# Hybrid sliding-window attention and gated linear attention block with gated output

A Trainium2 kernel in raw Bass, and a series of changes to it. Each change is traced through the code, then its result is given.

The kernel works through 4096 rows in 32 blocks of 128, in two phases that each run one instruction stream per engine. In the first phase `steps` drives a software pipeline: step `t` projects block `t` into `proj[u]` while the attention and gated-linear-attention work of block `b = t - 1` reads `proj[1 - u]`, and the split normalized rows and branch outputs leave through `hts` and `ots`. In the second phase `stepsb` reloads them, applies gates, the two branch projections, the output projection and the final norm. Several buffers are doubled by parity `u`, and matmul results pass through eight PSUM banks. The steps are ordered by queue order and by counting semaphores, most of whose awaited values are formulas in `t`, `b`, `h` and `u`.

## The inputs

The reference program's inputs, by name, type and shape:

~~~text
x: float32 [1, 4096, 1024]
positions: int32 [1, 4096]
g_in: float32 [1, 1024]
w_in: float32 [1, 1024, 4880]
w_alpha_up: float32 [1, 16, 256]
b_alpha: float32 [1, 256]
attn_sinks: float32 [1, 8]
g_gla_norm: float32 [1, 512]
w_out_a: float32 [1, 512, 1024]
w_out_b: float32 [1, 512, 1024]
w_o: float32 [1, 1024, 1024]
g_final: float32 [1024]
~~~

## The kernel

This version passes the check below. Parts that the changes do not touch are left out, as marked.

~~~python
from contextlib import ExitStack
import numpy as np
import concourse.bass as bass
from concourse import mybir
ALU = mybir.AluOpType
ACT = mybir.ActivationFunctionType
AX = mybir.AxisListType
F32 = mybir.dt.float32
F16 = mybir.dt.float16
I32 = mybir.dt.int32
U32 = mybir.dt.uint32
RMAX = bass.bass_isa.ReduceOp.max
P = 128
D = 1024
KT = D // P
SEQ = 4096
NBLK = SEQ // P
HEADS, KVH, HD = 8, 2, 64
GRP = HEADS // KVH
HALF = HD // 8
THETA = 500000.0
BH, BK, BV = 4, 64, 128
RANK = 16
CH = 64
EPS = 1e-6
NEG = -1e30
BIG_ARG = 40.0
MAGIC = 12582912.0
ROPE_OPS = 18
QC, KC, VC, ZAC = 0, 512, 640, 768
QBC, KBC, VBC, ZBC, ALC = 1280, 1536, 1792, 2304, 2816
NA = ALC + RANK
CHUNKS = [(c, min(c + 512, NA)) for c in range(0, NA, 512)]
NCH = len(CHUNKS)
GATE0 = NCH
OUTA, OUTB = GATE0 + 4, GATE0 + 5
WO0 = GATE0 + 6
NW = WO0 + 2
def two_pi_parts():
# ... lines 40 to 46 left out
    return parts + [float(np.float32(rest))]
def need(eng, sem, n):
    if isinstance(n, int) and n <= 0:
        return
    eng.wait_ge(sem, n)
def hybrid_block(nc, x, positions, g_in, w_in, w_alpha_up, b_alpha, attn_sinks, g_gla_norm,
                 w_out_a, w_out_b, w_o, g_final, out):
    with ExitStack() as ctx:
        def sb(name, shape, dt=F32, stack=ctx):
            return stack.enter_context(nc.sbuf_tensor(name, shape, dt))
        def sem(name):
            return ctx.enter_context(nc.semaphore(name))
        bank = [ctx.enter_context(nc.psum_tensor(f"bank{i}", [P, 512], F32)) for i in range(8)]
        hts = nc.dram_tensor("hts", [NBLK, P, 2 * KT * P], F16, kind="Internal").ap()
        ots = nc.dram_tensor("ots", [NBLK, P, 2 * KT * P], F16, kind="Internal").ap()
# ... lines 62 to 88 left out
        def gla_gain(n):
            return [ggla[:, k:k + 1] for k in range(BH)] if n == OUTB else None
# ... lines 91 to 107 left out
        def shaped(tile, n):
            k, w = chunk_source(n).shape[1:]
            return tile[:, 0:k * w].rearrange("p (k n) -> p k n", k=k)
        class Prep:
# ... lines 112 to 114 left out
            def load(self, sp, n):
                need(sp, s_wlo, n - 1)
                sp.dma_start(shaped(self.stage[n % 2], n), chunk_source(n)).then_inc(s_raw[n % 2], 16)
            def raw_here(self, eng, n):
                eng.wait_ge(s_raw[n % 2], 16 * (n // 2 + 1))
            def gain(self, act, n):
                gains = prep_gains(n)
# ... lines 122 to 139 left out
            def scales(self, dve, n):
                c = slice(n, n + 1)
                dve.wait_ge(s_wall, n + 1)
                dve.tensor_scalar(wpow[:, c], wall[:, c], 1e-30, None, ALU.max).then_inc(s_wsm, 1)
                dve.wait_ge(s_wsm, 4 * n + 1)
                dve.tensor_scalar(wpow[:, c].bitcast(U32), wpow[:, c].bitcast(U32), 0x7F800000, None,
                                  ALU.bitwise_and).then_inc(s_wsm, 1)
                dve.wait_ge(s_wsm, 4 * n + 2)
                dve.tensor_scalar(wscale[:, c], wpow[:, c], 2.0 ** -10, None, ALU.mult).then_inc(s_wsm, 1)
                dve.wait_ge(s_wsm, 4 * n + 3)
                dve.reciprocal(winv[:, c], wscale[:, c]).then_inc(s_wsm, 1)
            def split_hi(self, act, n):
                act.wait_ge(s_wsm, 4 * n + 4)
# ... lines 153 to 165 left out
            def on_scalar(self, act):
                for n in range(self.lo, self.hi + 1):
                    if n < self.hi:
                        self.gain(act, n)
                    if n > self.lo:
                        self.split_hi(act, n - 1)
            def on_vector(self, dve):
                for n in range(self.lo, self.hi + 1):
                    if n < self.hi:
                        self.maximum(dve, n)
                    if n > self.lo:
                        self.split_lo(dve, n - 1)
                    if n < self.hi:
                        self.scales(dve, n)
# ... lines 180 to 185 left out
        def rsqrt_table(act, s_v, n, s_t, k, v, ln, y):
            need(act, s_v, n)
            act.activation(ln, v, ACT.Ln).then_inc(s_t, 1)
            need(act, s_t, k + 1)
            act.activation(y, ln, ACT.Exp, scale=-0.5).then_inc(s_t, 1)
# ... lines 191 to 199 left out
        with ExitStack() as actx:
            def sa(name, shape, dt=F32):
                return sb(name, shape, dt, actx)
# ... lines 203 to 243 left out
            att = sa("att", [P, BH, P])
            state = sa("state", [P, 2, 2, BV])
            og = sa("og", [P, BH, BV])
            o16 = sa("o16", [P, 2, D], F16)
            oT = sa("oT", [P, 2, KT, P], F16)
            tri = sa("tri", [P, P])
            triT = sa("triT", [P, P])
            triN = sa("triN", [P, P])
            cosT = sa("cosT", [P, NBLK, HALF])
            sinT = sa("sinT", [P, NBLK, HALF])
            rt = sa("rt", [P, 4, HEADS + KVH, HALF])
            sinks = sa("sinks", [P, HEADS])
# ... lines 256 to 261 left out
            es = sa("es", [P, HEADS])
            rsum = sa("rsum", [P, HEADS])
            den = sa("den", [P, HEADS])
            rden = sa("rden", [P, HEADS])
            ss4 = sa("ss4", [P, BH])
            var4 = sa("var4", [P, BH])
            ln4 = sa("ln4", [P, BH])
            y4 = sa("y4", [P, BH])
            nt4 = sa("nt4", [P, BH])
            r4 = sa("r4", [P, BH])
            omax = sa("omax", [P, 2])
            oinv = sa("oinv", [P, 2])
            opow = sa("opow", [P, 2])
            tick = sa("tick", [P, 2])
            ang = brn[:, 0:256]
            pos_i = arena[:, 1, 1024:1024 + NBLK].bitcast(I32)
            pos_f = arena[:, 1, 1056:1056 + NBLK]
            s_x = [sem("x_even"), sem("x_odd")]
            s_xss = sem("x_square_sum")
            s_xv = sem("x_var")
            s_xt = sem("x_rsqrt_table")
            s_xn = sem("x_rsqrt_newton")
            s_x16 = sem("x_split")
            s_xtr = sem("x_transposed")
            s_hT = sem("hT_copied")
            s_hst = [sem("hT_stored_even"), sem("hT_stored_odd")]
            s_pj = sem("projected")
            s_evA = sem("evac_by_scalar")
            s_evD = sem("evac_by_vector")
            s_vb = sem("v_kept")
            s_rm = sem("rope_products")
            s_rp = sem("roped")
# ... lines 294 to 336 left out
            s_gat = sem("branches_gated")
            s_om = sem("out_maxima")
            s_o16 = sem("out_split")
            s_otr = sem("out_transposed")
            s_oT = sem("oT_copied")
            s_ost = sem("oT_stored")
            s_rope = sem("rotary_angles")
            s_trig = sem("rotary_tables")
            s_zero = sem("cleared")
            def dest_a(n):
                a, b = CHUNKS[n]
                return wh[:, :, a:b], wl[:, :, a:b]
            prep = Prep(0, NCH, [arena[:, 0, :], arena[:, 1, :]], dest_a)
            def steps(eng, step, lead=0):
                step(0, 0, 0)
                step(1, 0, 1)
                with eng.Fori(0, (NBLK - 4) // 2) as i:
                    for u in range(2):
                        step(i * 2 + (2 + u), i + 1, u)
                for t in range(NBLK - 2, NBLK + 2):
                    step(t, t // 2, t % 2)
            def known(t):
                return isinstance(t, int)
            def has_front(t):
                return not known(t) or t < NBLK
            def has_xprep(t):
                return not known(t) or t + 1 < NBLK
            def has_back(t):
                return not known(t) or 1 <= t <= NBLK
            def has_turn(t):
                return not known(t) or 2 <= t <= NBLK + 1
            block = actx.enter_context(nc.Block())
            @block.sync
            def _(sp):
# ... lines 371 to 381 left out
                prep.load(sp, 0)
                sp.wait_ge(s_trig, 2)
                for n in range(1, NCH):
                    prep.load(sp, n)
                def step(t, h, u):
                    if not known(t) or t + 2 < NBLK:
                        load_x(t + 2, h + 1, u)
                    if has_xprep(t):
                        need(sp, s_hT, (t + 2) * 2)
                        sp.dma_start(hts[bass.ds(t + 1, 1)].rearrange("a p n -> (a p) n"),
                                     hT[1 - u][:, :, :, :].rearrange("p a k t -> p (a k t)")
                                     ).then_inc(s_hst[1 - u], 16)
                    if has_turn(t):
                        need(sp, s_oT, (t - 1) * 2)
                        sp.dma_start(ots[bass.ds(t - 2, 1)].rearrange("a p n -> (a p) n"),
                                     oT[:, :, :, :].rearrange("p a k t -> p (a k t)")
                                     ).then_inc(s_ost, 16)
                sp.wait_ge(s_hT, 2)
                sp.dma_start(hts[0], hT[0][:, :, :, :].rearrange("p a k t -> p (a k t)")).then_inc(s_hst[0], 16)
                steps(sp, step)
                for s, n in ((s_hst[0], NBLK // 2), (s_hst[1], NBLK // 2), (s_ost, NBLK)):
                    sp.wait_ge(s, 16 * n)
            @block.gpsimd
            def _(pool):
# ... lines 406 to 411 left out
                for m in (ident, ident16):
                    pool.affine_select(out=m[:, :], in_=m[:, :], compare_op=ALU.not_equal, fill=1.0, base=0,
                                       pattern=[[-1, P]], channel_multiplier=1).then_inc(s_msk, 1)
                for m, op, sign in ((tri, ALU.is_ge, 1), (triT, ALU.is_ge, -1), (triN, ALU.is_gt, 1)):
                    pool.affine_select(out=m[:, :], in_=m[:, :], compare_op=op, fill=0.0, base=0,
                                       pattern=[[-sign, P]], channel_multiplier=sign).then_inc(s_msk, 1)
                pool.memset(q1[:, :, :, :], 0.0).then_inc(s_zero, 1)
                pool.memset(q5[:, :, :, :], 0.0).then_inc(s_zero, 1)
                pool.memset(state[:, :, :, :], 0.0).then_inc(s_zero, 1)
                pool.memset(att[:, :, :], 0.0).then_inc(s_zero, 1)
                pool.memset(carry[:, :, :], 0.0).then_inc(s_zero, 1)
                pool.memset(seg[:, :, :], 1.0).then_inc(s_zero, 1)
                pool.wait_ge(s_zero, 6)
                pool.memset(seg[:, :, 0:1], 0.0).then_inc(s_zero, 1)
                prep.on_gpsimd(pool)
                def step(t, h, u):
                    if not has_back(t):
                        return
                    b, pr = t - 1, proj[1 - u]
                    pool.wait_ge(s_evA, t * 3)
                    pool.wait_ge(s_evD, t * 3)
                    need(pool, s_pvo, b)
                    pool.wait_ge(s_trig, 2)
                    qk = pr[:, 0:VC].rearrange("p (h d) -> p h d", d=HD)
                    x1, x2 = qk[:, :, 0:HALF], qk[:, :, HALF:2 * HALF]
                    c = cosT[:, bass.ds(b, 1), :].broadcast_to([P, HEADS + KVH, HALF])
                    s = sinT[:, bass.ds(b, 1), :].broadcast_to([P, HEADS + KVH, HALF])
                    for n, (a, f) in enumerate(((x1, c), (x2, s), (x2, c), (x1, s))):
                        pool.tensor_tensor(rt[:, n], a, f, ALU.mult).then_inc(s_rm, 1)
                    pool.tensor_copy(vbuf[1 - u][:, :], pr[:, VC:VC + P]).then_inc(s_vb, 1)
                    need(pool, s_rm, t * 4)
                    pool.tensor_tensor(x1, rt[:, 0], rt[:, 1], ALU.subtract).then_inc(s_rp, 1)
                    pool.tensor_tensor(x2, rt[:, 2], rt[:, 3], ALU.add).then_inc(s_rp, 1)
                    need(pool, s_sle, t)
                    pool.tensor_tensor(sil[:, 0:512], sil[:, 0:512], pr[:, ZAC:ZAC + 512], ALU.mult).then_inc(s_sl, 1)
                    pool.tensor_tensor(sil[:, 512:], sil[:, 512:], pr[:, ZBC:ZBC + 512], ALU.mult).then_inc(s_sl, 1)
                steps(pool, step)
            @block.scalar
            def _(act):
                def x_squares(n, h, u):
                    need(act, s_x[u], 16 * h + 16)
                    act.activation(junk[:, :], xin[u][:, :], ACT.Square, accum_out=ss[:, :]).then_inc(s_xss, 1)
                def x_table(n):
                    rsqrt_table(act, s_xv, n + 1, s_xt, n * 2, var[:, :], lnv[:, :], y0[:, :])
# ... lines 456 to 468 left out
                        src = bank[0][:, :].rearrange("p (g j d) -> p g j d", g=KVH, j=GRP)
                        dst = proj[u][:, 0:512].rearrange("p (j g d) -> p g j d", g=KVH, j=GRP)
                        for g in range(KVH):
                            last = act.activation(dst[:, g], src[:, g], ACT.Copy, scale=wscale[:, 0:1])
                    else:
                        last = act.activation(proj[u][:, a:b], bank[0][:, 0:b - a], ACT.Copy,
                                              scale=wscale[:, c:c + 1])
                    last.then_inc(s_evA, 1)
                act.wait_ge(s_rope, 2 + 2 * ROPE_OPS + 3)
                act.activation(sinT[:, :, :].rearrange("p n i -> p (n i)"), ang, ACT.Sin).then_inc(s_trig, 1)
                act.activation(cosT[:, :, :].rearrange("p n i -> p (n i)"), brn[:, 256:512],
                               ACT.Sin).then_inc(s_trig, 1)
                x_squares(0, 0, 0)
                x_table(0)
                act.wait_ge(s_const, 16 * 6)
                prep.on_scalar(act)
                x_evac(0, 0, 0)
                def step(t, h, u):
                    b, pr = t - 1, proj[1 - u]
                    back = has_back(t)
                    if has_xprep(t):
                        x_squares(t + 1, h + u, 1 - u)
                        x_table(t + 1)
                    if has_front(t):
                        evac(t, u, 0)
                    if back:
# ... lines 495 to 517 left out
                        for hd in range(HEADS):
                            act.activation(scs[:, hd, :], scs[:, hd, :], ACT.Exp, bias=nm[:, hd:hd + 1],
                                           scale=HD ** -0.5, accum_out=rsum[:, hd:hd + 1]).then_inc(s_ex, 1)
                        need(act, s_dif, b * 4 + 4)
                        need(act, s_gq, b * 8)
# ... lines 523 to 538 left out
                    if back:
                        need(act, s_kt, t)
                        act.activation(k2[:, :, :].rearrange("p a t -> p (a t)"), bank[4][:, 0:256],
                                       ACT.Copy).then_inc(s_k2, 1)
                    if has_xprep(t):
                        x_evac(t + 1, h + u, 1 - u)
                    if back:
                        need(act, s_go, t)
                        act.activation(og[:, :, :].rearrange("p h v -> p (h v)"), bank[5][:, :],
                                       ACT.Copy).then_inc(s_og, 1)
                        need(act, s_og, t)
                        for hd in range(BH):
                            act.activation(junk[:, hd * BV:(hd + 1) * BV], og[:, hd, :], ACT.Square,
                                           accum_out=ss4[:, hd:hd + 1]).then_inc(s_gss, 1)
                        rsqrt_table(act, s_gv, t, s_gt, b * 2, var4[:, :], ln4[:, :], y4[:, :])
                steps(act, step)
            @block.tensor
            def _(pe):
                def turn16(tile, s_in, n_in):
                    need(pe, s_in, n_in)
                    for a in range(2):
                        dst = bank[2 + a][:, :].bitcast(F16)
                        for k in range(KT):
                            last = pe.transpose(dst[:, k * P:(k + 1) * P], tile[:, a, k * P:(k + 1) * P],
                                                ident16[:, :])
                    return last
                def chunk(t, u, c):
# ... lines 566 to 581 left out
                    last.then_inc(s_pj, 1)
                def qk_turn(t, b, pr):
                    need(pe, s_rp, t * 2)
                    need(pe, s_k2, b)
# ... lines 586 to 589 left out
                    pe.transpose(bank[5][:, 0:P], pr[:, KC:KC + P], ident[:, :])
                    pe.transpose(bank[5][0:RANK, P:2 * P], pr[:, ALC:NA], ident[:, :]).then_inc(s_t1, 1)
                    need(pe, s_st, b * 4)
                    for j in range(4):
# ... lines 594 to 644 left out
                def values(t, b, u):
# ... lines 646 to 661 left out
                    last.then_inc(s_kt, 1)
                def gla_out(t, b, pr):
                    need(pe, s_am, t)
                    need(pe, s_st, b * 4)
# ... lines 666 to 679 left out
                    last.then_inc(s_inc, 1)
                pe.wait_ge(s_msk, 5)
                turn16(x16, s_x16, 2).then_inc(s_xtr, 1)
                def step(t, h, u):
                    b, pr = t - 1, proj[1 - u]
                    front, back = has_front(t), has_back(t)
                    if front:
                        chunk(t, u, 0)
                    if back:
                        if known(t) and b == 0:
                            pe.wait_ge(s_const, 16 * 6)
                            pe.wait_ge(s_zero, 7)
                        qk_turn(t, b, pr)
                    if front:
                        chunk(t, u, 1)
                    if back:
                        logits(t, b)
                        if known(t) and b == 0:
                            scores0(t)
                        else:
                            scores(t, b, u)
                    if front:
                        chunk(t, u, 2)
                    if has_turn(t):
                        need(pe, s_zs, min(t, NBLK) * 2 if known(t) else t * 2)
                        need(pe, s_oT, (t - 2) * 2)
                        turn16(o16, s_o16, (t - 1) * 4).then_inc(s_otr, 1)
                    if front:
                        chunk(t, u, 3)
                    if back:
                        probs_turn(t, b)
                        gla_scores(t, b)
                    if front:
                        chunk(t, u, 4)
                    if back:
                        values(t, b, u)
                    if has_xprep(t):
                        if has_turn(t):
                            need(pe, s_oT, (t - 1) * 2)
                        elif back:
                            need(pe, s_zs, t * 2)
                        else:
                            need(pe, s_hT, 2)
                        turn16(x16, s_x16, (t + 2) * 2).then_inc(s_xtr, 1)
                    if front:
                        chunk(t, u, 5)
                    if back:
                        gla_out(t, b, pr)
                steps(pe, step)
            @block.vector
            def _(dve):
# ... lines 731 to 747 left out
                for _ in range(2):
# ... lines 749 to 752 left out
                    link(dve.tensor_scalar(n1, n0, 2.0 ** -11, MAGIC, ALU.mult, ALU.add))
                    link(dve.tensor_scalar(n1, n1, MAGIC, None, ALU.subtract))
                    link(dve.scalar_tensor_tensor(n0, n1, -2.0 ** 11, n0, ALU.mult, ALU.add))
                    link(dve.tensor_scalar(n0, n0, MAGIC, None, ALU.add))
                    link(dve.tensor_scalar(n0, n0, MAGIC, None, ALU.subtract))
                    for c in (c1, c2, c3):
                        for n, w in ((n2, 2.0 ** 22), (n1, 2.0 ** 11), (n0, 1.0)):
# ... lines 760 to 765 left out
                def x_start(n):
                    rsqrt_start(dve, s_xss, n + 1, s_xv, ss[:, :], var[:, :], D)
                def x_split(n, u):
                    rsqrt_newton(dve, s_xt, n * 2, s_xn, n * 4, var[:, :], y0[:, :], nt[:, 0:1], rstd[:, :])
                    need(dve, s_xn, n * 4 + 4)
                    need(dve, s_xtr, n)
                    dve.tensor_scalar(x16[:, 0], xin[u][:, :], rstd[:, 0:1], None, ALU.mult).then_inc(s_x16, 1)
                    need(dve, s_x16, n * 2 + 1)
                    dve.scalar_tensor_tensor(x16[:, 1], xin[u][:, :], rstd[:, 0:1], x16[:, 0], ALU.mult,
                                             ALU.subtract).then_inc(s_x16, 1)
                def evac(t, u, c):
                    a, b = CHUNKS[c]
                    dve.wait_ge(s_pj, t * NCH + (c + 1))
                    if c == 1:
                        need(dve, s_inc, t - 1)
                        need(dve, s_gat, t - 1)
                    dve.tensor_scalar(proj[u][:, a:b], bank[1][:, 0:b - a], wscale[:, c:c + 1], None,
                                      ALU.mult).then_inc(s_evD, 1)
                dve.memset(tick[:, :], 0.0)
                x_start(0)
                x_split(0, 0)
                prep.on_vector(dve)
                def wait_carrier():
                    dve.tensor_copy(tick[:, 0:1], tick[:, 1:2])
                def softmax_shift(t, b, first):
                    for g in range(KVH):
                        hs = slice(g * GRP, (g + 1) * GRP)
                        if first:
                            dve.memset(scs[:, hs, :], NEG).then_inc(s_pv0, 1)
                        need(dve, s_pv0, t * 2 - 1 + g)
                        need(dve, s_sc, b * 4 + 1 + 2 * g)
                        wait_carrier()
                        dve.copy_predicated(scs[:, hs, :],
                                            tri[:, :].bitcast(U32).unsqueeze(1).broadcast_to([P, GRP, P]),
                                            bank[(4, 6)[g]][:, :].rearrange("p (h k) -> p h k", h=GRP)
                                            ).then_inc(s_sel, 1)
                        need(dve, s_sel, b * 2 + 1 + g)
                        dve.tensor_reduce(mx[:, hs], scs[:, hs, :], AX.X, ALU.max).then_inc(s_mx, 1)
                    need(dve, s_mx, t * 2)
                    dve.scalar_tensor_tensor(mm[:, :], mx[:, :], HD ** -0.5, sinks[:, :], ALU.mult,
                                             ALU.max).then_inc(s_sm, 1)
                    need(dve, s_sm, b * 3 + 1)
                    dve.tensor_scalar(nm[:, :], mm[:, :], -1.0, None, ALU.mult).then_inc(s_sm, 1)
                    dve.tensor_tensor(dsk[:, :], sinks[:, :], mm[:, :], ALU.subtract).then_inc(s_sm, 1)
                def gate_sums(t, b):
# ... lines 811 to 851 left out
                def probs_mask(t, b):
                    need(dve, s_pvo, b)
                    for g in range(KVH):
                        hs = slice(g * GRP, (g + 1) * GRP)
                        need(dve, s_pt, b * 2 + 1 + g)
                        src = bank[(4, 6)[g]][:, :].rearrange("p (h k) -> p h k", h=GRP)
                        for dst, m in ((ptc, triT), (ptp, triN)):
                            dve.tensor_tensor(dst[:, hs, :], src, m[:, :].unsqueeze(1).broadcast_to([P, GRP, P]),
                                              ALU.mult).then_inc(s_ptm, 1)
                def step(t, h, u):
# ... lines 862 to 866 left out
                    if back:
                        if first:
                            dve.wait_ge(s_zero, 7)
                            dve.wait_ge(s_msk, 5)
                        dve.wait_ge(s_evA, t * 3)
                        dve.wait_ge(s_evD, t * 3)
                        need(dve, s_gat, b)
                        for n, c in enumerate((ZAC, ZBC)):
                            dve.tensor_scalar(sil[:, n * 512:(n + 1) * 512], pr[:, c:c + 512], -1.0, BIG_ARG,
                                              ALU.mult, ALU.min).then_inc(s_slm, 1)
                        need(dve, s_t1, b * 3 + 2)
# ... lines 878 to 880 left out
                        for n, c in enumerate((ZAC, ZBC)):
                            dve.scalar_tensor_tensor(sil[:, n * 512:(n + 1) * 512], pr[:, c:c + 512], -1.0,
                                                     sil[:, n * 512:(n + 1) * 512], ALU.mult,
                                                     ALU.max).then_inc(s_sll, 1)
# ... lines 885 to 888 left out
                    if back:
                        need(dve, s_z, t)
                        for p in range(2):
                            dve.tensor_scalar(zs[:, p * P:(p + 1) * P], bank[2][:, p * P:(p + 1) * P],
                                              bal[:, p:p + 1], None, ALU.add).then_inc(s_zs, 1)
                        need(dve, s_zs, t * 2)
                        dve.tensor_scalar(sp_, zs, -1.0, BIG_ARG, ALU.mult, ALU.min).then_inc(s_spm, 1)
                        softmax_shift(t, b, first)
                        gate_sums(t, b)
                        gla_factors(t, b)
                        need(dve, s_es, t)
                        need(dve, s_ex, t * 8)
                        dve.tensor_tensor(den[:, :], rsum[:, :], es[:, :], ALU.add).then_inc(s_den, 1)
                        need(dve, s_den, b * 2 + 1)
                        dve.reciprocal(rden[:, :], den[:, :]).then_inc(s_den, 1)
                        probs_mask(t, b)
                        need(dve, s_at, t)
                        wait_carrier()
                        dve.copy_predicated(att[:, :, :],
                                            triT[:, :].bitcast(U32).unsqueeze(1).broadcast_to([P, BH, P]),
                                            bank[5][:, :].rearrange("p (h t) -> p h t", h=BH)).then_inc(s_am, 1)
                    if front:
                        evac(t, u, 3)
                    if back:
                        need(dve, s_pvo, t)
                        need(dve, s_den, t * 2)
                        dve.tensor_tensor(brn[:, 0:512].rearrange("p (h d) -> p h d", h=HEADS),
                                          bank[7][:, :].rearrange("p (h d) -> p h d", h=HEADS),
                                          rden[:, :].unsqueeze(2).broadcast_to([P, HEADS, HD]),
                                          ALU.mult).then_inc(s_br, 1)
                    if front:
                        evac(t, u, 5)
                    if back:
                        need(dve, s_inc, t)
                        for p in range(2):
                            for hh in range(2):
                                r = slice(hh * BK, (hh + 1) * BK)
                                dve.scalar_tensor_tensor(
                                    state[r, p, hh, :], state[r, p, hh, :],
                                    e3[r, p * P + P - 1:p * P + P],
                                    bank[6][r, p * 256 + hh * BV:p * 256 + (hh + 1) * BV],
                                    ALU.mult, ALU.add).then_inc(s_st, 1)
                        rsqrt_start(dve, s_gss, t * 4, s_gv, ss4[:, :], var4[:, :], BV)
                        rsqrt_newton(dve, s_gt, b * 2, s_gn, b * 4, var4[:, :], y4[:, :], nt4[:, :], r4[:, :])
                        need(dve, s_gn, t * 4)
                        dve.tensor_tensor(brn[:, 512:].rearrange("p (h d) -> p h d", h=BH), og[:, :, :],
                                          r4[:, :].unsqueeze(2).broadcast_to([P, BH, BV]),
                                          ALU.mult).then_inc(s_br, 1)
                        need(dve, s_br, t * 2)
                        need(dve, s_sl, t * 2)
                        dve.tensor_tensor(brn, brn, sil, ALU.mult).then_inc(s_gat, 1)
                        need(dve, s_gat, t)
                        b2 = brn.rearrange("p (a n) -> p a n", a=2)
                        osc = oscale[:, bass.ds(b, 1), :].rearrange("p a b -> p (a b)")
                        dve.tensor_reduce(omax[:, :], b2, AX.X, ALU.max, apply_absolute_value=True
                                          ).then_inc(s_om, 1)
                        need(dve, s_om, b * 5 + 1)
                        dve.tensor_scalar(omax[:, :], omax[:, :], 1e-30, None, ALU.max).then_inc(s_om, 1)
                        need(dve, s_om, b * 5 + 2)
                        dve.tensor_scalar(omax[:, :].bitcast(U32), omax[:, :].bitcast(U32), 0x7F800000, None,
                                          ALU.bitwise_and).then_inc(s_om, 1)
                        need(dve, s_om, b * 5 + 3)
                        dve.tensor_scalar(opow[:, :], omax[:, :], 2.0 ** -10, None, ALU.mult).then_inc(s_om, 1)
                        need(dve, s_om, b * 5 + 4)
                        dve.tensor_copy(osc, opow[:, :])
                        dve.reciprocal(oinv[:, :], opow[:, :]).then_inc(s_om, 1)
                        need(dve, s_om, t * 5)
                        need(dve, s_otr, b)
                        for a in range(2):
                            dve.tensor_scalar(o16[:, 0, a * 512:(a + 1) * 512], b2[:, a], oinv[:, a:a + 1],
                                              None, ALU.mult).then_inc(s_o16, 1)
                        need(dve, s_o16, b * 4 + 2)
                        for a in range(2):
                            dve.scalar_tensor_tensor(o16[:, 1, a * 512:(a + 1) * 512], b2[:, a],
                                                     oinv[:, a:a + 1], o16[:, 0, a * 512:(a + 1) * 512],
                                                     ALU.mult, ALU.subtract).then_inc(s_o16, 1)
                steps(dve, step)
        with ExitStack() as bctx:
            def sc_(name, shape, dt=F32):
                return sb(name, shape, dt, bctx)
# ... lines 969 to 1015 left out
            s_fin = sem("finished")
            s_out = [sem("stored_even"), sem("stored_odd")]
            def dest_b(n):
                if n < OUTA:
                    a = (n - GATE0) * 512
                    return gh[:, 0, :, a:a + 512], gh[:, 1, :, a:a + 512]
                if n < WO0:
                    return wa[:, n - OUTA, 0], wa[:, n - OUTA, 1]
                a = (n - WO0) * 512
                return wo[:, 0, :, a:a + 512], wo[:, 1, :, a:a + 512]
            prepb = Prep(GATE0, NW, [barena[:, 0, :], barena[:, 1, :]], dest_b)
            def stepsb(eng, step):
                step(0, 0, 0)
                with eng.Fori(0, (NBLK - 2) // 2) as i:
                    step(i * 2 + 1, i, 1)
                    step(i * 2 + 2, i + 1, 0)
                step(NBLK - 1, NBLK // 2 - 1, 1)
                step(NBLK, NBLK // 2, 0)
            def frontb(t):
                return not isinstance(t, int) or t < NBLK
            def tailb(t):
                return not isinstance(t, int) or t >= 1
            block = bctx.enter_context(nc.Block())
            @block.sync
            def _(sp):
                prepb.on_sync(sp)
                sp.wait_ge(s_wlo, NW)
                sp.dma_start(gfin, g_final.partition_broadcast(P)).then_inc(s_gf, 16)
                def load(t, h, u):
                    need(sp, s_y, (t - 1) * 4)
                    sp.dma_start(hb[u][:, :, :, :].rearrange("p a k t -> p (a k t)"),
                                 hts[bass.ds(t, 1)].rearrange("a p n -> (a p) n")).then_inc(s_hb[u], 16)
                    sp.dma_start(ob[u][:, :, :, :].rearrange("p a k t -> p (a k t)"),
                                 ots[bass.ds(t, 1)].rearrange("a p n -> (a p) n")).then_inc(s_ob[u], 16)
                    need(sp, s_r, (t - 1) * 2)
                    sp.dma_start(xb[u][:, :], x[bass.ds(t * P, P), :]).then_inc(s_xb[u], 16)
                load(0, 0, 0)
                def step(t, h, u):
                    if not isinstance(t, int) or t + 1 < NBLK:
                        load(t + 1, h + u, 1 - u)
                    if tailb(t):
                        need(sp, s_fin, t)
                        sp.dma_start(out[bass.ds((t - 1) * P, P), :], fin[1 - u]).then_inc(s_out[1 - u], 16)
                stepsb(sp, step)
                for s in s_out:
                    sp.wait_ge(s, 16 * (NBLK // 2))
            @block.gpsimd
            def _(pool):
                prepb.on_gpsimd(pool)
                def step(t, h, u):
                    if frontb(t):
                        for j in range(2):
                            need(pool, s_yt, t * 4 + 2 * j + 2)
                            need(pool, s_m16, t * 2)
                            pool.tensor_tensor(mg[:, j * 512:(j + 1) * 512], ta, tb, ALU.add).then_inc(s_mg, 1)
                stepsb(pool, step)
            @block.scalar
            def _(act):
                prepb.on_scalar(act)
                def sigmoids(t, j):
                    for a in range(2):
                        n = 2 * j + a
                        need(act, s_gm, t * 4 + n + 1)
                        act.activation(sg[j][a], sg[j][a], ACT.Exp).then_inc(s_gx, 1)
                        need(act, s_gx, t * 8 + 2 * n + 1)
                        act.activation(sg[j][a], sg[j][a], ACT.Ln, bias=1.0).then_inc(s_gx, 1)
                    for a in range(2):
                        need(act, s_gl, t * 4 + 2 * j + a + 1)
                        act.activation(sg[j][a], sg[j][a], ACT.Exp, scale=-1.0).then_inc(s_sg, 1)
                def step(t, h, u):
                    if frontb(t):
                        sigmoids(t, 0)
                    if tailb(t):
                        need(act, s_mt, t)
                        need(act, s_w, (t - 1) * 2)
                        for a in range(2):
                            act.activation(mT[:, a].rearrange("p k t -> p (k t)"),
                                           bank[4 + a][:, :].bitcast(F16), ACT.Copy).then_inc(s_mT, 1)
                    if frontb(t):
                        sigmoids(t, 1)
                    if tailb(t):
                        need(act, s_r, t * 2)
                        act.activation(junkb[:, :], res, ACT.Square, accum_out=ss[:, :]).then_inc(s_fss, 1)
                        rsqrt_table(act, s_fv, t, s_ft, (t - 1) * 2, var[:, :], lnv[:, :], y0[:, :])
                stepsb(act, step)
# ... lines 1101 to 1141 left out
                def step(t, h, u):
                    if frontb(t):
                        need(pe, s_hb[u], 16 * h + 16)
                        gate(t, u, 0, 0)
                        gate(t, u, 0, 1)
                    if tailb(t):
                        merged_turn(t)
                    if frontb(t):
                        need(pe, s_ob[u], 16 * h + 16)
                        branch(t, u, 0, 0)
                        branch(t, u, 0, 1)
                    if tailb(t):
                        final(t, 0)
                        final(t, 1)
                    if frontb(t):
                        for a in range(2):
                            gate(t, u, 1, a)
                        for a in range(2):
                            branch(t, u, 1, a)
                stepsb(pe, step)
            @block.vector
            def _(dve):
# ... lines 1164 to 1191 left out
                def step(t, h, u):
                    front, tail = frontb(t), tailb(t)
                    if front:
                        softplus_gates(t, 0)
                        dve.tensor_tensor(ysc[:, :], oscale[:, bass.ds(t, 1), :].rearrange("p a b -> p (a b)"),
                                          wscale[:, OUTA:OUTB + 1], ALU.mult).then_inc(s_ys, 1)
                        need(dve, s_ys, t + 1)
                        merge(t, 0)
                    if tail:
                        dve.tensor_scalar(rsc[:, :], wscale[:, WO0:WO0 + 2], msc[:, 0:1], None,
                                          ALU.mult).then_inc(s_rs, 1)
                        need(dve, s_rs, t)
                        need(dve, s_xb[1 - u], 16 * (h + u))
                        need(dve, s_fn, (t - 1) * 4)
                        need(dve, s_fin, t - 1)
                        for j in range(2):
                            need(dve, s_w, (t - 1) * 2 + j + 1)
                            dve.scalar_tensor_tensor(res[:, j * 512:(j + 1) * 512], bank[6 + j][:, :],
                                                     rsc[:, j:j + 1], xb[1 - u][:, j * 512:(j + 1) * 512],
                                                     ALU.mult, ALU.add).then_inc(s_r, 1)
                    if front:
                        softplus_gates(t, 1)
                        merge(t, 1)
                        need(dve, s_mg, t * 2 + 2)
                        dve.tensor_reduce(mmax[:, :], mg, AX.X, ALU.max, apply_absolute_value=True
                                          ).then_inc(s_ms, 1)
                        need(dve, s_ms, t * 5 + 1)
                        dve.tensor_scalar(mmax[:, :], mmax[:, :], 1e-30, None, ALU.max).then_inc(s_ms, 1)
                        need(dve, s_ms, t * 5 + 2)
                        dve.tensor_scalar(mmax[:, :].bitcast(U32), mmax[:, :].bitcast(U32), 0x7F800000, None,
                                          ALU.bitwise_and).then_inc(s_ms, 1)
                        need(dve, s_ms, t * 5 + 3)
                        dve.tensor_scalar(msc[:, :], mmax[:, :], 2.0 ** -10, None, ALU.mult).then_inc(s_ms, 1)
                        need(dve, s_ms, t * 5 + 4)
                        dve.reciprocal(minv[:, :], msc[:, :]).then_inc(s_ms, 1)
                        need(dve, s_ms, t * 5 + 5)
                        need(dve, s_mt, t)
                        dve.tensor_scalar(m16[:, 0], mg, minv[:, 0:1], None, ALU.mult).then_inc(s_m16, 1)
                        need(dve, s_m16, t * 2 + 1)
                        dve.scalar_tensor_tensor(m16[:, 1], mg, minv[:, 0:1], m16[:, 0], ALU.mult,
                                                 ALU.subtract).then_inc(s_m16, 1)
                    if tail:
                        rsqrt_start(dve, s_fss, t, s_fv, ss[:, :], var[:, :], D)
                        rsqrt_newton(dve, s_ft, (t - 1) * 2, s_fn, (t - 1) * 4, var[:, :], y0[:, :],
                                     nt[:, 0:1], rstd[:, :])
                        need(dve, s_fn, t * 4)
                        need(dve, s_out[1 - u], 16 * (h - 1 + u))
                        dve.scalar_tensor_tensor(fin[1 - u], res, rstd[:, 0:1], gfin, ALU.mult,
                                                 ALU.mult).then_inc(s_fin, 1)
                stepsb(dve, step)
_INS = ["x", "positions", "g_in", "w_in", "w_alpha_up", "b_alpha", "attn_sinks", "g_gla_norm",
        "w_out_a", "w_out_b", "w_o", "g_final"]
def kernel(**inputs):
# ... lines 1245 to 1250 left out
    for name in _INS:
# ... lines 1252 to 1256 left out
        args.append(nc.dram_tensor(f"in_{name}_dram", a.shape, _mybir.dt.from_np(a.dtype),
                                   kind="ExternalInput").ap())
    out = nc.dram_tensor("out_0_dram", (SEQ, D), _mybir.dt.float32, kind="ExternalOutput").ap()
# ... lines 1260 to 1263 left out
~~~

## The check

Each version is built for the chip and then run in the instruction-level simulator with its race detector on. The run must end, and the outputs must be finite and agree with the reference within bounds. A version can fail by a data race (a PSUM bank conflict among them), a semaphore race, a deadlock, NaN or inf, wrong values, a read of memory that it has not written, or a refusal by the build. The simulator fills memory that was never written with NaN and refuses most reads of bytes that still belong to an earlier tile.

## Change 1, to the kernel above

~~~diff
--- before.py
+++ after.py
@@ -271,8 +271,6 @@
             r4 = sa("r4", [P, BH])
             omax = sa("omax", [P, 2])
             oinv = sa("oinv", [P, 2])
-            opow = sa("opow", [P, 2])
-            tick = sa("tick", [P, 2])
             ang = brn[:, 0:256]
             pos_i = arena[:, 1, 1024:1024 + NBLK].bitcast(I32)
             pos_f = arena[:, 1, 1056:1056 + NBLK]
@@ -431,14 +429,14 @@
                     pool.wait_ge(s_evA, t * 3)
                     pool.wait_ge(s_evD, t * 3)
                     need(pool, s_pvo, b)
-                    pool.wait_ge(s_trig, 2)
+                    pool.tensor_copy(vbuf[1 - u][:, :], pr[:, VC:VC + P]).then_inc(s_vb, 1)
                     qk = pr[:, 0:VC].rearrange("p (h d) -> p h d", d=HD)
                     x1, x2 = qk[:, :, 0:HALF], qk[:, :, HALF:2 * HALF]
                     c = cosT[:, bass.ds(b, 1), :].broadcast_to([P, HEADS + KVH, HALF])
                     s = sinT[:, bass.ds(b, 1), :].broadcast_to([P, HEADS + KVH, HALF])
+                    pool.wait_ge(s_trig, 2)
                     for n, (a, f) in enumerate(((x1, c), (x2, s), (x2, c), (x1, s))):
                         pool.tensor_tensor(rt[:, n], a, f, ALU.mult).then_inc(s_rm, 1)
-                    pool.tensor_copy(vbuf[1 - u][:, :], pr[:, VC:VC + P]).then_inc(s_vb, 1)
                     need(pool, s_rm, t * 4)
                     pool.tensor_tensor(x1, rt[:, 0], rt[:, 1], ALU.subtract).then_inc(s_rp, 1)
                     pool.tensor_tensor(x2, rt[:, 2], rt[:, 3], ALU.add).then_inc(s_rp, 1)
@@ -781,12 +779,9 @@
                         need(dve, s_gat, t - 1)
                     dve.tensor_scalar(proj[u][:, a:b], bank[1][:, 0:b - a], wscale[:, c:c + 1], None,
                                       ALU.mult).then_inc(s_evD, 1)
-                dve.memset(tick[:, :], 0.0)
                 x_start(0)
                 x_split(0, 0)
                 prep.on_vector(dve)
-                def wait_carrier():
-                    dve.tensor_copy(tick[:, 0:1], tick[:, 1:2])
                 def softmax_shift(t, b, first):
                     for g in range(KVH):
                         hs = slice(g * GRP, (g + 1) * GRP)
@@ -794,7 +789,6 @@
                             dve.memset(scs[:, hs, :], NEG).then_inc(s_pv0, 1)
                         need(dve, s_pv0, t * 2 - 1 + g)
                         need(dve, s_sc, b * 4 + 1 + 2 * g)
-                        wait_carrier()
                         dve.copy_predicated(scs[:, hs, :],
                                             tri[:, :].bitcast(U32).unsqueeze(1).broadcast_to([P, GRP, P]),
                                             bank[(4, 6)[g]][:, :].rearrange("p (h k) -> p h k", h=GRP)
@@ -903,7 +897,6 @@
                         dve.reciprocal(rden[:, :], den[:, :]).then_inc(s_den, 1)
                         probs_mask(t, b)
                         need(dve, s_at, t)
-                        wait_carrier()
                         dve.copy_predicated(att[:, :, :],
                                             triT[:, :].bitcast(U32).unsqueeze(1).broadcast_to([P, BH, P]),
                                             bank[5][:, :].rearrange("p (h t) -> p h t", h=BH)).then_inc(s_am, 1)
@@ -948,10 +941,9 @@
                         dve.tensor_scalar(omax[:, :].bitcast(U32), omax[:, :].bitcast(U32), 0x7F800000, None,
                                           ALU.bitwise_and).then_inc(s_om, 1)
                         need(dve, s_om, b * 5 + 3)
-                        dve.tensor_scalar(opow[:, :], omax[:, :], 2.0 ** -10, None, ALU.mult).then_inc(s_om, 1)
+                        dve.tensor_scalar(osc, omax[:, :], 2.0 ** -10, None, ALU.mult).then_inc(s_om, 1)
                         need(dve, s_om, b * 5 + 4)
-                        dve.tensor_copy(osc, opow[:, :])
-                        dve.reciprocal(oinv[:, :], opow[:, :]).then_inc(s_om, 1)
+                        dve.reciprocal(oinv[:, :], osc).then_inc(s_om, 1)
                         need(dve, s_om, t * 5)
                         need(dve, s_otr, b)
                         for a in range(2):
~~~

The change removes `tick`, `wait_carrier` and `opow`, writes the power-of-two scale straight into `osc` for `reciprocal` to read, and moves the `vbuf` copy ahead of the rotary products. Two things are to be checked: whether each `copy_predicated` still starts only after its waits on `s_pv0`, `s_sc` or `s_at` are met, and whether `osc` is complete when `reciprocal` and the second phase read it.

`wait_carrier()` ran `dve.tensor_copy(tick[:, 0:1], tick[:, 1:2])`, which increments no semaphore and feeds no `copy_predicated`. In `softmax_shift`, `need(dve, s_pv0, t * 2 - 1 + g)` and `need(dve, s_sc, b * 4 + 1 + 2 * g)` now stand directly before the copy; `need(dve, s_at, t)` does so for `att`. The Trainium skill, page "PSUM — Partial Sum Buffer", calls the VectorE queue strict FIFO, so neither copy passes its waits.

The `tensor_scalar` into `osc` makes the fourth of five `s_om` increments of a block. `need(dve, s_om, b * 5 + 4)` holds `reciprocal` until that write is done, and `reciprocal` makes the fifth, matching `need(dve, s_om, t * 5)`. The second phase reads `oscale` on the same vector engine, which has passed these waits for all 32 blocks.

The moved `vbuf` copy still follows the waits on `s_evA`, `s_evD` and `s_pvo`. It passes the four products and one wait, on `s_trig`, which guards `cosT` and `sinT`; it reads columns 640 to 767, and the rotary writes stay below 640.

Verdict: it passes the check.

Result: the version passed the check.

## Change 2, to the kernel above

~~~diff
--- before.py
+++ after.py
@@ -347,12 +347,12 @@
                 a, b = CHUNKS[n]
                 return wh[:, :, a:b], wl[:, :, a:b]
             prep = Prep(0, NCH, [arena[:, 0, :], arena[:, 1, :]], dest_a)
-            def steps(eng, step, lead=0):
-                step(0, 0, 0)
-                step(1, 0, 1)
-                with eng.Fori(0, (NBLK - 4) // 2) as i:
+            def steps(eng, step):
+                for t in range(4):
+                    step(t, t // 2, t % 2)
+                with eng.Fori(0, (NBLK - 6) // 2) as i:
                     for u in range(2):
-                        step(i * 2 + (2 + u), i + 1, u)
+                        step(i * 2 + (4 + u), i + 2, u)
                 for t in range(NBLK - 2, NBLK + 2):
                     step(t, t // 2, t % 2)
             def known(t):
~~~

The change makes `steps` emit the first four steps unrolled, starts its `Fori` loop at step 4 with one fewer iteration, and drops the unused parameter `lead`. Two things are to be checked: whether the loop and the unrolled steps together cover every `t` once with matching `h` and `u`, and whether steps 2 and 3, now with a known `t`, issue the waits and increments the other engines count on.

`NBLK` is 32. The unrolled part emits `t` = 0 to 3. The loop makes (32 - 6) // 2 = 13 trips, and `i * 2 + (4 + u)` runs from 4 to 29. The last `for` emits 30 to 33, so 34 steps appear once each. In the loop `t // 2` equals `i + 2` and `t % 2` equals `u`, which are the values passed. All five engines call `steps` with two arguments, so their streams stay aligned and `lead` is not missed.

For a symbolic `t`, `has_front`, `has_xprep`, `has_back` and `has_turn` all return true. At `t` = 2 and 3 they are true by value: 3 and 4 are below 32, and both steps lie within 1 to 32 and 2 to 33. `t + 2 < NBLK` also holds.

`b` is 1 or 2, so the tensor engine's `b == 0` branches stay closed. `min(t, NBLK) * 2` equals `t * 2`. `need(pe, s_oT, (t - 2) * 2)` asks for 0 at `t` = 2 and is dropped, which any semaphore already meets.

Verdict: it passes the check.

Result: the version passed the check.

## Change 3, on top of change 2

~~~diff
--- before.py
+++ after.py
@@ -478,6 +478,7 @@
                 act.activation(sinT[:, :, :].rearrange("p n i -> p (n i)"), ang, ACT.Sin).then_inc(s_trig, 1)
                 act.activation(cosT[:, :, :].rearrange("p n i -> p (n i)"), brn[:, 256:512],
                                ACT.Sin).then_inc(s_trig, 1)
+                act.preload_act_table_set("natural_log_exp_and_others")
                 x_squares(0, 0, 0)
                 x_table(0)
                 act.wait_ge(s_const, 16 * 6)
@@ -1025,10 +1026,11 @@
                 return wo[:, 0, :, a:a + 512], wo[:, 1, :, a:a + 512]
             prepb = Prep(GATE0, NW, [barena[:, 0, :], barena[:, 1, :]], dest_b)
             def stepsb(eng, step):
-                step(0, 0, 0)
-                with eng.Fori(0, (NBLK - 2) // 2) as i:
-                    step(i * 2 + 1, i, 1)
-                    step(i * 2 + 2, i + 1, 0)
+                for t in range(3):
+                    step(t, t // 2, t % 2)
+                with eng.Fori(0, (NBLK - 4) // 2) as i:
+                    step(i * 2 + 3, i + 1, 1)
+                    step(i * 2 + 4, i + 2, 0)
                 step(NBLK - 1, NBLK // 2 - 1, 1)
                 step(NBLK, NBLK // 2, 0)
             def frontb(t):
@@ -1071,6 +1073,7 @@
                 stepsb(pool, step)
             @block.scalar
             def _(act):
+                act.preload_act_table_set("natural_log_exp_and_others")
                 prepb.on_scalar(act)
                 def sigmoids(t, j):
                     for a in range(2):
~~~

The change preloads the activation table set `natural_log_exp_and_others` in both scalar blocks and makes `stepsb` unroll its first three steps before a shorter loop. Two things are to be checked: whether every activation after each preload runs with a table set that holds its function, and whether `stepsb` visits every `t` once with the `h` and `u` that the waits on `s_hb`, `s_ob`, `s_xb` and `s_out` need.

The first preload stands behind the two `ACT.Sin` activations, and the printed functions after it are `Square`, `Ln`, `Exp` and `Copy`. The second block prints `Exp`, `Ln`, `Copy` and `Square`. The Trainium skill, page "ScalarE: Activation LUTs", states that this set holds both exp and ln, that cheap functions are filler in every set, and that the compiler puts a load before each activation that needs one. The preload names no tensor and raises no semaphore, so data and counts stay as they were.

`stepsb` emits 0, 1 and 2, then makes (32 - 4) // 2 = 14 trips giving 3, 5 to 29 and 4, 6 to 30, then 31 and 32. That is 33 steps, once each. For `i * 2 + 3` the half is `i + 1` with parity 1; for `i * 2 + 4` it is `i + 2` with parity 0, as passed.

At `t` = 2, `16 * h + 16` is 32 on `s_hb[0]` and `s_ob[0]`, matching the loads of blocks 0 and 2. `16 * (h + u)` is 16 on `s_xb[1]`, the load of block 1. `16 * (h - 1 + u)` is 0, and at `t` = 3 it is 16 on `s_out[0]`, the store of block 0.

Verdict: it passes the check.

Result: the version passed the check.

## Change 4, to the kernel above

~~~diff
--- before.py
+++ after.py
@@ -781,7 +781,6 @@
                         need(dve, s_gat, t - 1)
                     dve.tensor_scalar(proj[u][:, a:b], bank[1][:, 0:b - a], wscale[:, c:c + 1], None,
                                       ALU.mult).then_inc(s_evD, 1)
-                dve.memset(tick[:, :], 0.0)
                 x_start(0)
                 x_split(0, 0)
                 prep.on_vector(dve)
~~~

The change deletes the `memset` that clears `tick` at the start of the vector engine's work in the first phase and leaves `wait_carrier` as it was. Two things are to be checked: whether `tick[:, 1:2]` has been written before `wait_carrier` reads it, and whether `x_start(0)` is correctly ordered as the instruction that now stands in place of the `memset`.

`tick` is a [128, 2] buffer from `sa("tick", [P, 2])`, and the deleted `dve.memset(tick[:, :], 0.0)` filled both of its columns. `wait_carrier` runs `dve.tensor_copy(tick[:, 0:1], tick[:, 1:2])`: it reads column 1 and writes column 0, so repeating it never fills column 1. Step 0 has no back half. In step 1, with `b` = 0, `softmax_shift` reaches its first `wait_carrier()` at `g` = 0, and that copy reads column 1 with no write in front of it.

`x_start(0)` hands `rsqrt_start` the semaphore `s_xss` with the count `n + 1` = 1, which the single `.then_inc(s_xss, 1)` of `x_squares(0, 0, 0)` supplies. The `memset` touched only `tick` and raised no semaphore, so this place keeps its ordering.

The first carrier is thus a read of memory the version has not written, which the check forbids. On a chip the stray value would only move from one column of `tick` to the other, while `scs`, `att` and the outputs take nothing from that copy.

Verdict: it reads memory that it has not written, or goes out of bounds.

Result: the version read memory that it had not written, or went out of bounds.

~~~text
RuntimeError: Attempt to read data for sbuf tensor tick (id: 82) accessed memory that's uninitialized
~~~

## Change 5, on top of change 1

~~~diff
--- before.py
+++ after.py
@@ -271,6 +271,8 @@
             r4 = sa("r4", [P, BH])
             omax = sa("omax", [P, 2])
             oinv = sa("oinv", [P, 2])
+            opow = sa("opow", [P, 2])
+            tick = sa("tick", [P, 2])
             ang = brn[:, 0:256]
             pos_i = arena[:, 1, 1024:1024 + NBLK].bitcast(I32)
             pos_f = arena[:, 1, 1056:1056 + NBLK]
@@ -546,7 +548,7 @@
                                        ACT.Copy).then_inc(s_og, 1)
                         need(act, s_og, t)
                         for hd in range(BH):
-                            act.activation(junk[:, hd * BV:(hd + 1) * BV], og[:, hd, :], ACT.Square,
+                            act.activation(junk[:, 0:BV], og[:, hd, :], ACT.Square,
                                            accum_out=ss4[:, hd:hd + 1]).then_inc(s_gss, 1)
                         rsqrt_table(act, s_gv, t, s_gt, b * 2, var4[:, :], ln4[:, :], y4[:, :])
                 steps(act, step)
~~~

The change directs all four `ACT.Square` outputs over `og` to `junk[:, 0:BV]` instead of four separate column ranges, and declares `opow` and `tick` again. Two things are to be checked: whether successive writes to `junk[:, 0:BV]` are ordered as the race detector requires, and whether the two added buffers fit in SBUF beside the others of the first phase.

The loop `for hd in range(BH)` issues four `ACT.Square` activations in a row. In the version it starts from, their outputs cover columns 0 to 127, 128 to 255, 256 to 383 and 384 to 511 of `junk`, which do not meet. Now all four write columns 0 to 127. `need(act, s_og, t)` stands before the loop, and the next wait, on `s_gv` inside `rsqrt_table`, comes after all four. Each raises `s_gss`, but the scalar engine waits for nothing between them.

Queue order does not close that gap: the Trainium skill, page "ScalarE: Activation LUTs", measures back-to-back ACTIVATEs as overlapping. In step 1 the write for `hd` = 1 meets the unfinished write for `hd` = 0 in `junk`, a write-after-write without synchronization. The wanted sums go to separate columns of `ss4` through `accum_out`, so these overlapping scratch writes would not spoil them on a chip; the detector's rule is what breaks.

`opow` and `tick` are [128, 2] in fp32, 8 bytes per partition each. The kernel above holds both in the same place, so the 16 bytes fit.

Verdict: it fails with a data race.

Result: the version failed with a data race.

~~~text
RaceCondition: Single-core race (core 0)
WRITE(junk) without proper synchronization with prior op WRITE(junk) which is Activation instruction #104, but this WRITE is only synchronized with Activation instructions through #103.
Prior Instruction I-479 : ACT Activation wait:S[gla_out_copied]>=1 out=[dt.float16@junk_set:[[1024, 128], [1, 128]], dt.float32@ss4_set:[[4, 128], [1, 1]]] in=[dt.float32@og_set:[[512, 128], [1, 128]], 0, 1, 0] func=ActivationFunctionType.Square  update:S[gla_square_sum]++1
Current Instruction I-480 : ACT Activation out=[dt.float16@junk_set:[[1024, 128], [1, 128]], dt.float32@ss4_set+1:[[4, 128], [1, 1]]] in=[dt.float32@og_set+128:[[512, 128], [1, 128]], 0, 1, 0] func=ActivationFunctionType.Square  update:S[gla_square_sum]++1
~~~
